# A change to a kernel

A Trainium2 kernel in Tile. Each change is traced through the code before it is run; then its result is given, and at the end why.

## The inputs

From the reference program:

~~~python
D_MODEL = 1024
BATCH = 1
SEQ = 1024
DEPTH = 1
CTX_LEN = 256
GRID_W = 64
CONV_K = 4
NORM_EPS = 1e-6
LRU_W = 1024
LRU_BLOCKS = 8
LRU_BW = LRU_W // LRU_BLOCKS
LRU_C = 8.0
GDN_HEADS = 8
GDN_DK = 128
GDN_DV = 128
GDN_CHUNK = 64
GDN_QKV = 2 * GDN_HEADS * GDN_DK + GDN_HEADS * GDN_DV
GDN_SCALE = GDN_DK ** -0.5
SSD_INNER = 1024
SSD_HEADDIM = 64
SSD_HEADS = SSD_INNER // SSD_HEADDIM
SSD_GROUPS = 2
SSD_STATE = 128
SSD_CHUNK = 128
SSD_XBC = SSD_INNER + 2 * SSD_GROUPS * SSD_STATE
N_BRANCH = 3
BRANCH_W = 1024
N_GROUPS = 4
EXPERTS_PER_GROUP = 8
N_EXPERTS = N_GROUPS * EXPERTS_PER_GROUP
TOP_K = 2
EXPERT_FF = 512
MOE_BLOCK = 128
IN_SIZES = (LRU_W, LRU_W, GDN_QKV, GDN_HEADS * GDN_DV, 2 * GDN_HEADS, 2 * GDN_HEADS,
            SSD_INNER, SSD_XBC, 2 * SSD_HEADS, N_BRANCH * D_MODEL)
IN_WIDTH = sum(IN_SIZES)
kernel_name = "hybrid_lru_gdn_ssd_hmoe_dit"
~~~

The reference program's inputs, by name, type and shape:

~~~text
x: float32 [1, 1024, 1024]
c: float32 [1, 1024]
ctx: float32 [1, 256, 1024]
c_ctx: float32 [1024]
w_mod: float32 [1, 1024, 6144]
b_mod: float32 [1, 6144]
norm1_w: float32 [1, 1024]
norm2_w: float32 [1, 1024]
w_in: float32 [1, 1024, 11840]
lru_conv_w: float32 [1, 4, 1024]
lru_conv_b: float32 [1, 1024]
lru_wa: float32 [1, 2, 8, 128, 128]
lru_ba: float32 [1, 2, 1024]
lru_wi: float32 [1, 2, 8, 128, 128]
lru_bi: float32 [1, 2, 1024]
lru_lambda: float32 [1, 2, 1024]
gdn_conv_w: float32 [1, 4, 3072]
gdn_a_log: float32 [1, 2, 8]
gdn_dt_bias: float32 [1, 2, 8]
gdn_norm_w: float32 [1, 128]
ssd_conv_w: float32 [1, 4, 1536]
ssd_conv_b: float32 [1, 1536]
ssd_a_log: float32 [1, 2, 16]
ssd_dt_bias: float32 [1, 2, 16]
ssd_d: float32 [1, 2, 16]
ssd_norm_w: float32 [1, 1024]
w_branch: float32 [1, 3, 1024, 1024]
w_out: float32 [1, 1024, 1024]
router_group_w: float32 [1, 1024, 4]
router_group_b: float32 [1, 4]
router_expert_w: float32 [1, 1024, 32]
router_expert_b: float32 [1, 32]
expert_w1: float32 [1, 32, 1024, 512]
expert_w3: float32 [1, 32, 1024, 512]
expert_w2: float32 [1, 32, 512, 1024]
final_norm_w: float32 [1024]
~~~

## The kernel

This version passes the check below. Parts that the changes do not touch are left out, as marked.

~~~python
from collections import deque
from contextlib import ExitStack
import numpy as np
import concourse.bacc as bacc
import concourse.bass as bass
import concourse.tile as tile
from concourse import mybir
from concourse.bass_utils import run_bass_kernel_spmd
F32 = mybir.dt.float32
F32R = mybir.dt.float32r
I32 = mybir.dt.int32
U32 = mybir.dt.uint32
# ... lines 13 to 16 left out
DRAM = bass.MemoryType.DRAM
P = 128
D = 1024
KT = D // P
# ... lines 21 to 31 left out
RAWS = 7
WB = 3
# ... lines 34 to 115 left out
CFIRST = True
CM = None
# ... lines 118 to 127 left out
        self.used = {}
# ... lines 129 to 198 left out
    def tile(self, shape, dt, tag=None, name=None, bufs=None):
        kw = {k: v for k, v in (("tag", tag), ("bufs", bufs)) if v}
        t = self.p.tile(shape, dt, name=name, **kw)
        q = self.old.setdefault(tag or name, deque())
        n = bufs or self.kw.get("bufs", 1)
        self.clk.avail[t.tensor.name] = self.clk.used.get(q.popleft(), 0.0) if tag and len(q) == n else self.floor
        q.append(t.tensor.name)
        self.names.append(t.tensor.name)
        return t
# ... lines 208 to 223 left out
class Core:
# ... lines 225 to 232 left out
        self.flags = set()
        self.live = [0, 0]
        self.gates = 0
    def pool(self, name, bufs=1, **kw):
        return self.ctx.enter_context(self.clk.pool(self.tc, name=name, bufs=bufs, **kw))
    def consts(self):
# ... lines 239 to 241 left out
        self.ident = cp.tile([P, P], F32, name="ident")
# ... lines 243 to 279 left out
    def mmblock(self, ps, hi, lo, rhs, n, mid=None, kouter=False, gate=None):
# ... lines 281 to 295 left out
    def run(self, jobs):
        for j in jobs:
# ... lines 298 to 301 left out
            hi, lo = self.ws.get()
# ... lines 303 to 328 left out
    def tick(self, idle=False):
# ... lines 330 to 343 left out
        if idle and not moved and self.post:
            later = [r + m for _, r, m in self.post if r + m > clk.now]
            assert later, "side tasks wait for each other"
            clk.t["tensor"] = min(later) + 1e-6
    def add(self, gen, first=False, margin=None):
        self.post.insert(0 if first else len(self.post), [gen, 0.0, MARGIN if margin is None else margin])
    def wait(self, *flags):
        while not all(f in self.flags for f in flags):
            yield True
    def take(self, pool, tag, n=1):
        while pool.used[tag] + n > pool.bufs[tag]:
            yield True
        pool.used[tag] += n
    def until(self, *flags):
        while not all(f in self.flags for f in flags):
# ... lines 359 to 394 left out
                    ps = self.aux.tile([P, 512], F32, tag="aux", name="pmr")
# ... lines 396 to 405 left out
    def start(self, xp):
# ... lines 407 to 432 left out
        for T in (4, 6):
# ... lines 434 to 452 left out
            ps = self.aux.tile([P, 512], F32, tag="aux", name="pst")[:, :len(xs) * P]
# ... lines 454 to 459 left out
        pt = pm[0]
# ... lines 461 to 470 left out
        def put(ps, h, k, c0, n, col, i):
            tmp = xp.tile([P, 512], F32, tag="tmp", name="tmp", bufs=3)[:, :n]
            hi, lo = [a[:, k, c0:c0 + n] for a in h]
            sc = dict(func=AF.Identity, scale=s1[:, k, col:col + 1], bias=m0[:, k, col:col + 1])
# ... lines 475 to 531 left out
        for _ in self.softplus(self.sp4, nl, lc, [P, 16], "lsp"):
# ... lines 533 to 535 left out
    def lru_conv(self, b, ps, wts):
# ... lines 537 to 541 left out
        yield from self.wait(("lx", b))
# ... lines 543 to 547 left out
        yield from self.wait(("ls", b, 0), ("ls", b, 1))
# ... lines 549 to 553 left out
        yield from self.wait(("ly", b))
# ... lines 555 to 558 left out
    def lru_scan(self, b, d, u, wts, hs):
# ... lines 560 to 568 left out
                pg = self.aux.tile([P, 512], F32, tag="aux", name="psg")
# ... lines 570 to 573 left out
        if b:
            yield from self.wait(("lt", b - 1, d))
        if d:
            yield from self.wait(("lg", b, 0))
# ... lines 578 to 596 left out
        yield from self.wait(("la", b, 1 - d))
# ... lines 598 to 651 left out
    def smalls(self, ps, n, t0, lat):
# ... lines 653 to 662 left out
        for i, v in enumerate(views):
            pa = self.aux.tile([P, 512], F32, tag="aux", name="pa")
# ... lines 665 to 679 left out
        if lat:
            yield from self.wait(("sm", False))
        ts = slice(t0, t0 + nt)
        nc.scalar.activation(out=t["beta"][:, ts, :], in_=raw[:, 0:nt, 0:16], func=AF.Sigmoid)
        for pre, c0, w, r0 in (("g", 16, 16, 0), ("s", 32, 32, 16)):
# ... lines 685 to 694 left out
            nc.vector.tensor_tensor(out=t[pre + "lo"][:, ts, :], in0=gn, in1=hi.bitcast(F32), op=ALU.subtract)
# ... lines 696 to 699 left out
                pc = self.aux.tile([P, 512], F32, tag="aux", name="pc")
# ... lines 701 to 705 left out
            pt = self.aux.tile([P, 512], F32, tag="aux", name="pt")
# ... lines 707 to 736 left out
    def ssd_block(self, b, ps, n, lat, dst, flag):
# ... lines 738 to 741 left out
        chan, tok, col = dst
# ... lines 743 to 757 left out
        if tok is not None:
            for t0 in range(0, n // P, 4):
                m = min(4, n // P - t0)
                yield from self.room()
                pt = self.aux.tile([P, 512], F32, tag="aux", name="ptr")
# ... lines 763 to 779 left out
        ps = self.aux.tile([P, 512], F32, tag="aux", name="pss")
        nc.tensor.matmul(ps, lhsT=bt, rhs=xd.rearrange("p a b -> p (a b)"), start=True, stop=True)
# ... lines 782 to 785 left out
    def ssd_ctx_jobs(self, g):
        ids = [BB + g] + [XB + 4 * g + i for i in range(4)]
        st = {}
        def states():
            yield from self.wait(("sm", False), *[("sc", b) for b in ids])
# ... lines 791 to 799 left out
        def done(b, ps, lat):
            if not st:
                if g:
                    self.until(("sst", 0))
                st["xs"] = self.sc.tile([P, 2, 512], F32, tag="xs", name="xsc")
                st["bt"] = self.sc.tile([P, 2, P], F32, tag="bt", name="btc")
# ... lines 806 to 817 left out
    def ssd_intra(self, g, T, s, t0):
# ... lines 819 to 823 left out
        pc = self.aux.tile([P, 512], F32, tag="aux", name="pcb")
# ... lines 825 to 832 left out
        for q in range(2):
            h0 = 8 * g + 4 * q
            gm = sp.tile([P, 4, 4, P], F32R, tag=f"gm{s}", name="gm")
# ... lines 836 to 844 left out
            pa = self.aux.tile([P, 512], F32, tag="aux", name="parg")
# ... lines 846 to 849 left out
            for h in range(4):
                nc.scalar.activation(out=t1[:, h, :], in_=cb[:, 0, :], func=AF.Copy,
                                     scale=t["ssp"][:, T + 2, h0 + h:h0 + h + 1])
# ... lines 853 to 863 left out
        py = self.aux.tile([P, 512], F32, tag="aux", name="py")
# ... lines 865 to 869 left out
    def ssd_scan(self, g, d, t0):
# ... lines 871 to 873 left out
        st = self.sst[g][d]
        sv = st.rearrange("p (a b) -> p a b", b=64)
        xs, ya = t0["xs"], t0["ya"]
        for k in range(8):
# ... lines 878 to 883 left out
            yield from self.wait(("si", g, T))
            ps = self.aux.tile([P, 512], F32, tag="aux", name="pcs")
# ... lines 886 to 894 left out
                ps = self.aux.tile([P, 512], F32, tag="aux", name="pss")
                nc.tensor.matmul(ps, lhsT=t0["bt"][:, T, :], rhs=xd.rearrange("p a b -> p (a b)"), start=True,
                                 stop=True)
# ... lines 898 to 901 left out
    def ssd_group(self, g, t0):
# ... lines 903 to 909 left out
        yield from self.wait(("ss", g, 0), ("ss", g, 1))
        self.flags.add(("sg", g))
    def ssd_gate(self, b, ps, ya):
# ... lines 913 to 920 left out
        for t0 in (0, 4):
            pt = self.aux.tile([P, 512], F32, tag="aux", name="ptz")
# ... lines 923 to 929 left out
    def ssd_final(self, g, ya):
        nc = self.nc
        sp = self.sp
        yield from self.wait(*[("sz", SZ + 4 * g + c) for c in range(4)])
        ss = sp.tile([P, 8], F32, tag="ss", name="ss")
        for T in range(8):
# ... lines 936 to 941 left out
        for T in range(8):
# ... lines 943 to 946 left out
        for c in range(4):
            yield from self.take(sp, "cv")
            o = sp.tile([P, SEQ], F32, tag="cv", name="o")
            ov = o.rearrange("p (r w) -> p w r", w=GW)
            for t0 in (0, 4):
                pt = self.aux.tile([P, 512], F32, tag="aux", name="pto")
                for i in range(4):
                    nc.tensor.transpose(pt[:, i * P:(i + 1) * P], ya[:, t0 + i, c * P:(c + 1) * P], self.ident)
                nc.scalar.activation(out=ov[:, 8 * t0:8 * t0 + 32, :], in_=pt.rearrange("p (w r) -> p w r", r=ROWS),
                                     func=AF.Copy, scale=self.pp["snw"][:, 4 * g + c:4 * g + c + 1])
                yield
            nc.sync.dma_start(out=self.br[2][4 * g + c], in_=o)
            sp.used["cv"] -= 1
        self.flags.add(("sf", g))
    def ssd_jobs(self, g, n):
# ... lines 962 to 974 left out
        def group():
            yield from self.wait(("sm", True), ("sst", g), *[("sl", b) for b in ids])
            if g:
                yield from self.wait(("sf", g - 1))
            t["ya"] = self.sp.tile([P, 8, 512], F32, tag="ya", name="ya")
            yield from self.ssd_group(g, t)
        def zs(b, ps, lat):
            self.add(self.ssd_gate(b, ps, t["ya"]))
        return [begin] + [(b, "lat", done) for b in ids] + [lambda: self.add(group())] + self.gate_jobs(n) + \
# ... lines 984 to 994 stand in the diff
            b |= dict.fromkeys([n for n in parts if n[0] == "u" or n[2] == "1"], 1)
            b |= {f"{n}{d}": 1 for d in range(2) for n in ("k2", "w", "S")}
        return BufPool(self.clk, tc, "gdn", b)
    def gdn_fixed(self, lat):
        nc = self.nc
        self.Yf = self.gx.tile([P, 2, 8, P], F32, name="Yf")
        nc.vector.memset(self.Yf, 0.0)
        self.tri = self.gx.tile([P, 2, 32], F32, name="tri")
        for q in range(4):
# ... lines 1004 to 1011 stand in the diff
        if n == CTX:
            yield
        self.nc.scalar.activation(out=out, in_=out, func=AF.Silu)
        yield
        self.flags.add(flag)
    def gdn_keys(self, bt, norms=True, keys=True):
        nc = self.nc
        g = self.gd
        yield from self.room()
        pk = self.aux.tile([P, 512], F32, tag="aux", name="pk")
        for e in range(4):
            nc.tensor.transpose(pk[:, e * P:(e + 1) * P], bt.kT(e), self.ident)
        if keys:
            bt.kt = g.tile([P, 4, P], F32, tag="kt", name="kt")
            nc.scalar.activation(out=bt.kt.rearrange("p t c -> p (t c)"), in_=pk, func=AF.Copy)
        if norms:
            jk = g.tile([P, 4, P], F32, tag="jk", name="jk")
            nc.scalar.activation(out=jk.rearrange("p t c -> p (t c)"), in_=pk, func=AF.Square)
            sk = g.tile([P, 4], F32, tag="sm", name="sk")
            nc.vector.tensor_reduce(out=sk, in_=jk, axis=AX.X, op=ALU.add)
            nc.vector.tensor_scalar(out=sk, in0=sk, scalar1=EPS, scalar2=None, op0=ALU.add)
            bt.nr = g.tile([P, 4], F32, tag="sm", name="nr")
            nc.scalar.activation(out=bt.nr, in_=sk, func=AF.Sqrt)
            nc.vector.reciprocal(out=sk, in_=sk)
            bt.D = g.tile([P, 2, 4], F32, tag="D", name="D")
# ... lines 1037 to 1039 left out
    def gdn_values(self, bt):
        nc = self.nc
        g = self.gd
        yield from self.room()
        pv = self.aux.tile([P, 512], F32, tag="aux", name="pv")
        for e in range(4):
            nc.tensor.transpose(pv[:, e * P:(e + 1) * P], bt.vT(e), self.ident)
        bt.vp = g.tile([P, 4, P], F32, tag="vp", name="vp")
        nc.vector.tensor_tensor(out=bt.vp, in0=pv.rearrange("p (t c) -> p t c", c=P),
                                in1=bt.nr.unsqueeze(2).to_broadcast([P, 4, P]), op=ALU.mult)
        yield
    def gdn_decays(self, bt):
        nc = self.nc
        g = self.gd
        pa = yield from self.bank("parg")
        for d in range(2):
            sg = 1 if d == 0 else -1
# ... lines 1057 to 1062 stand in the diff
                                        channel_multiplier=-sg)
# ... lines 1064 to 1075 stand in the diff
                nc.tensor.matmul(pq[:, e, :], lhsT=bt.kT(e), rhs=bt.qT(e), start=True, stop=True)
            bt.at = g.tile([P, 4, P], F32, tag="at", name="at")
            nc.vector.tensor_tensor(out=bt.at, in0=pq, in1=dec, op=ALU.mult)
            yield
        yield from self.room()
        pk = self.aux.tile([P, 4, P], F32, tag="aux", name="pkk")
        for e in range(4):
            nc.tensor.matmul(pk[:, e, :], lhsT=bt.kT(e), rhs=bt.kT(e), start=True, stop=True)
        nc.vector.tensor_tensor(out=dec, in0=pk, in1=dec, op=ALU.mult)
        yield
        yield from self.gdn_blocks(bt, dec)
        if bt.lat:
            yield from self.room()
            pq = self.aux.tile([P, 512], F32, tag="aux", name="pq")
            for e in range(4):
                nc.tensor.transpose(pq[:, e * P:(e + 1) * P], bt.qT(e), self.ident)
            jk = g.tile([P, 4, P], F32, tag="jk", name="jk")
            nc.scalar.activation(out=jk.rearrange("p t c -> p (t c)"), in_=pq, func=AF.Square)
            f = bt.T // 4
            if f == 0:
                bt.t["ssq"] = g.tile([P, 8], F32, tag="ssq", name="ssq")
            nc.vector.tensor_reduce(out=bt.t["ssq"][:, 4 * f:4 * f + 4], in_=jk, axis=AX.X, op=ALU.add)
            yield
    def gdn_blocks(self, bt, A):
# ... lines 1100 to 1102 left out
        if "B" not in bt.t:
            if n and n != 50:
                yield from self.wait(("gbd", n - 1))
            bt.t["B"] = [self.gd.tile(sh, F32, tag=nm, name=nm) for nm, sh in
                         (("Bd", [P, 2, 8, 32]), ("B32", [P, 8, 32]), ("B64", [P, 8, 64]))]
        Bd, B32, B64 = bt.t["B"]
        def put(out, d, r, c):
            nc.vector.tensor_tensor(out=out[r], in0=A[r, :, c], op=ALU.mult,
                                    in1=bt.D[r, d, :].unsqueeze(2).to_broadcast([r.stop - r.start, 4, c.stop - c.start]))
        for d in range(2):
            for q in range(4):
                r = slice(32 * q, 32 * q + 32)
                put(Bd[:, d, es, :], d, r, r)
            yield
        o = Bd[:, :, es, :]
        nc.vector.tensor_tensor(out=o, in0=o, in1=self.tri.unsqueeze(2).to_broadcast([P, 2, 4, 32]), op=ALU.mult)
        for d, a, b in ((0, 0, 1), (0, 2, 3), (1, 1, 0), (1, 3, 2)):
            put(B32[:, es, :], d, slice(32 * a, 32 * a + 32), slice(32 * b, 32 * b + 32))
        yield
        for d in range(2):
            put(B64[:, es, :], d, slice(64 * d, 64 * d + 64), slice(64 - 64 * d, 128 - 64 * d))
        yield
    def gdn_pre(self, bts):
# ... lines 1126 to 1129 left out
        for bt in bts:
            self.add(batch(bt))
        yield from self.wait(*[("ga", bt.id) for bt in bts])
        self.add(self.gdn_inverse(bts))
    def gdn_inverse(self, bts):
        nc = self.nc
        g = self.gd
        aux = self.aux
# ... lines 1138 to 1143 left out
        Bd, B32, B64 = bts[0].t["B"]
        Bo = t("Bo", 32)
# ... lines 1146 to 1172 left out
        Yq = t("Yq", 32)
# ... lines 1174 to 1177 left out
        Zq = t("Zq", 32)
# ... lines 1179 to 1188 left out
        p1 = aux.tile([P, 2, 8, 32], F32, tag="aux", name="p1")
# ... lines 1190 to 1194 left out
        py = aux.tile([P, 2, 8, 32], F32, tag="aux", name="py")
# ... lines 1196 to 1201 left out
        if bts[0].h:
            yield from self.wait(("gop", bts[0].id - 2, 1))
        Yf = self.Yf
        for i, bt in enumerate(bts):
# ... lines 1206 to 1219 left out
        p2 = aux.tile([P, 8, 32], F32, tag="aux", name="p2")
# ... lines 1221 to 1229 left out
        pb = yield from self.bank("po")
        po = pb[:, 0:2 * P].rearrange("p (a b) -> p a b", b=32)
        yield from self.room()
        pz = aux.tile([P, 8, 32], F32, tag="aux", name="pz")
# ... lines 1234 to 1252 left out
        p3 = aux.tile([P, 8, 64], F32, tag="aux", name="p3")
# ... lines 1254 to 1257 left out
        P3 = flat(t("Bq", 32)).rearrange("p (e c) -> p e c", c=64)
        nc.scalar.activation(out=P3, in_=p3, func=AF.Copy)
        yield
        yield from self.room()
        p4 = aux.tile([P, 8, 64], F32, tag="aux", name="p4")
# ... lines 1263 to 1268 left out
        g.used["Bq"] -= 1
        yield
        for bt in bts:
            self.flags.add(("gi", bt.id))
    def gdn_ops(self, bt, d, p, first=False):
        nc = self.nc
        g = self.gd
        W = None
        if not first:
            kg = g.tile([P, 4, P], F32, tag="jk", name="ktg")
            for e in range(4):
                nc.scalar.activation(out=kg[:, e, :], in_=bt.kt[:, e, :], func=AF.Copy, scale=bt.col("ge1", d, e))
            yield
            yield from self.room()
            pw = self.aux.tile([P, 4, P], F32, tag="aux", name="pw")
            for e in range(4):
                nc.tensor.matmul(pw[:, e, :], lhsT=kg[:, e, :], rhs=bt.Yf[:, d, e, :], start=True, stop=True)
            W = g.tile([P, 4, P], F32, tag=f"WT{p}{d}", name="WT")
            nc.scalar.activation(out=W, in_=pw, func=AF.Copy)
            yield
        yield from self.room()
        pu = self.aux.tile([P, 4, P], F32, tag="aux", name="pu")
        for e in range(4):
            nc.tensor.matmul(pu[:, e, :], lhsT=bt.Yf[:, d, e, :], rhs=bt.vp[:, e, :], start=True, stop=True)
        u = g.tile([P, 4, P], F32, tag=f"uD{p}{d}", name="uD")
        for e in range(4):
            nc.scalar.activation(out=u[:, e, :], in_=pu[:, e, :], func=AF.Copy, scale=bt.D[:, d, e:e + 1])
        yield
        bt.op[d] = (W, u)
    def gdn_head_ops(self, h, bts):
        if h > 1:
            yield from self.wait(("gch", h - 2))
        yield from self.wait(("gpre", h))
        for bt in bts:
            yield from self.gdn_keys(bt, norms=False)
        self.flags.add(("gkt", h))
        yield from self.wait(("gb", VB + h), *[("gop", 2 * h - 2, 1)] * (h > 0))
        for bt in bts:
            yield from self.gdn_values(bt)
        self.gd.used["vc"] -= 1
# ... lines 1309 to 1317 stand in the diff
            self.add(block(b, ps))
        def block(b, ps):
            yield from self.take(self.sc, "gv")
            u = self.sc.tile([P, CTX], F32, tag="gv", name="gv")
            yield from self.gdn_block(b - QB, ps, CTX, u, ("gc", b))
            self.nc.sync.dma_start(out=self.kvd[b - KB], in_=u)
            self.sc.used["gv"] -= 1
        return [(x + h, "ctx", done) for h in range(8) for x in (KB, VB)]
    def gdn_ctx_jobs(self):
        bts = {}
        def load(n, hb):
            a = self.gd.tile([P, 4, 2, P], F32, tag=n + "c", name="kvc")
# ... lines 1330 to 1333 left out
        def begin():
            for hb in (0, 4):
                t = {"k": load("k", hb)}
                bts[hb] = [Batch(self, t, False, T, hb, hb // 2 + T) for T in range(2)]
                self.add(pre(hb))
        def pre(hb):
            yield from self.take(self.gd, "vc")
            bts[hb][0].t["v"] = load("v", hb)
            if hb:
                yield from self.wait(("gp", hb - 4))
            yield from self.gdn_pre(bts[hb])
            for bt in bts[hb]:
                yield from self.gdn_values(bt)
            self.gd.used["vc"] -= 1
            self.flags.add(("gp", hb))
            yield from self.wait(*[("gi", bt.id) for bt in bts[hb]])
            for d in range(2):
                if hb:
                    yield from self.wait(("gs", hb - 4, d))
                for k in range(2):
                    yield from self.gdn_ops(bts[hb][k if d == 0 else 1 - k], d, k, k == 0)
                self.add(scan(hb, d))
            self.flags.add(("gop", 100 + hb // 2, 1))
        def scan(hb, d):
            nc, g = self.nc, self.gd
            S = g.tile([P, 4, P], F32, tag=f"S{d}", name="Sc")
            for k in range(2):
                bt = bts[hb][k if d == 0 else 1 - k]
                W, w = bt.op[d]
                k2 = g.tile([P, 4, P], F32, tag=f"k2{d}", name="k2")
                for e in range(4):
                    nc.scalar.activation(out=k2[:, e, :], in_=bt.kt[:, e, :], func=AF.Copy, scale=bt.col("ge2", d, e))
                if k:
                    yield
                    yield from self.room()
                    pw = self.aux.tile([P, 4, P], F32, tag="aux", name="pws")
                    for e in range(4):
                        nc.tensor.matmul(pw[:, e, :], lhsT=W[:, e, :], rhs=S[:, e, :], start=True, stop=True)
                    u, w = w, g.tile([P, 4, P], F32, tag=f"w{d}", name="w")
                    for e in range(4):
                        nc.vector.scalar_tensor_tensor(out=w[:, e, :], in0=pw[:, e, :], scalar=bt.D[:, d, e:e + 1],
                                                       in1=u[:, e, :], op0=ALU.mult, op1=ALU.add)
                yield
                yield from self.room()
                ps = self.aux.tile([P, 4, P], F32, tag="aux", name="pds")
                for e in range(4):
                    nc.tensor.matmul(ps[:, e, :], lhsT=k2[:, e, :], rhs=w[:, e, :], start=True, stop=True)
                if k == 0:
                    nc.vector.tensor_copy(out=S, in_=ps)
                else:
                    for e in range(4):
                        nc.vector.scalar_tensor_tensor(out=S[:, e, :], in0=S[:, e, :], scalar=bt.col("ge3", d, e),
                                                       in1=ps[:, e, :], op0=ALU.mult, op1=ALU.add)
                yield
            nc.scalar.dma_start(out=self.sgd[hb:hb + 4, d].rearrange("h p c -> p h c"), in_=S)
            self.flags.add(("gs", hb, d))
        return [begin]
    def gdn_chain(self, h, bts, og):
        nc = self.nc
        g = self.gd
        if h > 1:
            yield from self.wait(("gch", h - 2))
        st = [g.tile([P, P], F32, tag="S", name="S") for _ in range(2)]
        for d in range(2):
            nc.sync.dma_start(out=st[d], in_=self.sgd[h, d])
# ... lines 1399 to 1451 stand in the diff
        g = self.gd
        def part(x, c):
# ... lines 1454 to 1460 stand in the diff
            ms = g.tile([P, 4], F32, tag="ms", name="ms")
            nc.vector.tensor_reduce(out=ms, in_=jk, axis=AX.X, op=ALU.add)
            nc.vector.tensor_scalar(out=ms, in0=ms, scalar1=1.0 / P, scalar2=EPS * EPS * P, op0=ALU.mult, op1=ALU.add)
            m2 = ms.rearrange("p (q c) -> p q c", c=2)
            nc.vector.scalar_tensor_tensor(out=m2, in0=part(bts[0].t["ssq"], 2), scalar=EPS * P, in1=m2, op0=ALU.mult,
# ... lines 1466 to 1472 stand in the diff
            yield from self.room()
            pt = self.aux.tile([P, 512], F32, tag="aux", name="pot")
            for i in range(4):
                nc.tensor.transpose(pt[:, i * P:(i + 1) * P], o[:, i, :], self.ident)
            self.flags.add(("go", h, f))
            zv = part(zs[h], 256)
            nc.vector.scalar_tensor_tensor(out=zv, in0=pt.rearrange("p (q c) -> p q c", c=256), scalar=self.pp["gnw"],
                                           in1=zv, op0=ALU.mult, op1=ALU.mult)
# ... lines 1481 to 1483 left out
    def gdn_jobs(self, n):
        zs, bts = {}, {}
        def begin(h):
            if h > 2 and not LAZYK:
                self.until(("gch", h - 3))
            t = {}
            bts[h] = [Batch(self, t, True, 4 * f, h, 2 * h + f) for f in range(2)]
            self.add(pre(h))
            self.add(self.gdn_head_ops(h, bts[h]))
        def done(b, ps, lat):
            w, h = divmod(b - QB, 8)
# ... lines 1495 to 1502 stand in the diff
                yield from self.take(self.gd, "vc")
            t[n] = self.gd.tile([P, SEQ], F32, tag="vc" if w == 2 else n, name=n + "T")
            yield from self.gdn_block(b - QB, ps, SEQ, t[n], ("gb", b))
        def pre(h):
            if h:
                yield from self.wait(("gpre", h - 1))
            yield from self.wait(("gb", KB + h))
            yield from self.gdn_pre(bts[h])
# ... lines 1511 to 1515 left out
        def zblock(h, ps):
            if h:
                yield from self.wait(("gh", h - 1))
            zs[h] = z = self.gd.tile([P, SEQ], F32, tag="gz", name="gz")
            self.nc.scalar.activation(out=z, in_=ps, func=AF.Silu)
            self.give(ps)
            self.flags.add(("gz", h))
        def head(h):
            og = {}
            self.add(self.gdn_chain(h, bts[h], og), CFIRST, CM)
            self.add(self.gdn_out(h, bts[h], og, zs), OFIRST)
# ... lines 1527 to 1534 left out
    def split(self, hi, lo, src, scale=1.0):
        nc = self.nc
        nc.scalar.activation(out=hi, in_=src, func=AF.Copy, scale=scale)
        if scale == 1.0:
            self.cnt += 1
            eng = nc.gpsimd if self.cnt % 3 == 0 else nc.vector
            eng.tensor_tensor(out=lo, in0=src, in1=hi.bitcast(F32), op=ALU.subtract)
        else:
            nc.vector.scalar_tensor_tensor(out=lo, in0=src, scalar=scale, in1=hi.bitcast(F32), op0=ALU.mult,
                                           op1=ALU.subtract)
# ... lines 1545 to 1547 left out
    def stage(self, pool, dst, src):
        raw = pool.tile([P, SEQ], F32, tag="st", name="st", bufs=2)
# ... lines 1550 to 1556 left out
    def merge(self, cur):
# ... lines 1558 to 1562 left out
        for k in range(3):
            nx = []
            for j in range(KT):
                hi, lo = self.ws.get()
# ... lines 1567 to 1592 left out
    def out_proj(self, acc):
# ... lines 1594 to 1613 left out
            xt = mg.tile([P, D], F32, tag="st", name="xt", bufs=2)
# ... lines 1615 to 1627 left out
        def router(T, h):
            hT = mg.tile([P, KT, P], F32, tag="hT", name="hT", bufs=1)
            for f in range(2):
                pt = self.aux.tile([P, 512], F32, tag="aux", name="pth")
# ... lines 1632 to 1635 left out
            pl = self.aux.tile([P, 512], F32, tag="aux", name="pl")
# ... lines 1637 to 1640 left out
            pr = self.aux.tile([P, 512], F32, tag="aux", name="plt")
            nc.tensor.transpose(pr[:, 0:36], lt, self.ident[0:36, 0:36])
            nc.vector.tensor_tensor(out=self.lg[:, T, :], in0=pr[:, 0:36], in1=rb, op=ALU.add)
        for T in range(8):
# ... lines 1645 to 1712 left out
        for T in range(n):
# ... lines 1714 to 1733 left out
    def route(self, rp):
# ... lines 1735 to 1742 left out
        pl = self.aux.tile([P, 512], F32, tag="aux", name="ple")
        pt = self.aux.tile([P, 512], F32, tag="aux", name="ptot")
# ... lines 1745 to 1769 left out
        one, ov, sc, col, dbl, ob, nx = [t([32], x) for x in ("one", "ov", "sc", "col", "dbl", "ob", "nx")]
# ... lines 1771 to 1782 left out
        col = ab[:, 0]
# ... lines 1784 to 1798 left out
        px = self.aux.tile([P, 512], F32, tag="aux", name="pidx")
# ... lines 1800 to 1825 left out
        pe = self.aux.tile([P, 512], F32, tag="aux", name="pexp")
# ... lines 1827 to 1842 left out
    def xsplit(self, xg, n):
# ... lines 1844 to 1846 left out
        lo = pool.tile([P, n, P], F32R, tag=f"xl{n}", name="xl", bufs=2)
        for f in range(n // 4):
            pt = self.pst.tile([P, 512], F32, tag="pst", name="pst")
# ... lines 1850 to 1859 left out
    def wsplit(self, raw, pool_lo):
# ... lines 1861 to 1863 left out
        lo = self.ep.tile([P, 2048], F32R, tag="wl", name="wl", bufs=WB)
# ... lines 1865 to 1874 left out
        for _ in range(2):
# ... lines 1876 to 1894 left out
    def expert_down(self, st, xs, cols, last=False):
        nc = self.nc
        ps = [[self.psh.tile([P, FF], F32, tag="bank", name="psy", bufs=6) for _ in range(2)] for _ in xs]
# ... lines 1898 to 1907 left out
        for y, col in zip(ps, cols):
# ... lines 1909 to 1953 left out
    def experts(self, st):
# ... lines 1955 to 1959 left out
        def take(v):
            x = []
            for _ in vis[v]:
                i = self.taken
                self.taken += 1
                x.append(self.xsplit(self.xg[i % 2], 8))
                if todo:
                    g = todo.popleft()
                    self.xgather(g, self.idx[:, seq[g]:seq[g] + 1])
            return x
# ... lines 1970 to 1974 left out
        for e in range(NE + 1):
            gx = [self.xsplit(a, 4) for a in g] if e else None
# ... lines 1977 to 1980 left out
            if e:
                self.expert_down(st, gx, [self.dst[:, c:c + 1] for c in vis[e - 1]], e == NE)
# ... lines 1983 to 1997 left out
    def combine(self, out):
# ... lines 1999 to 2001 left out
        for T in range(8):
            if T < RAWS:
                y.append(self.ep.tile([P, 2, D], F32, tag="raw", name="y", bufs=RAWS))
            else:
                y.append(self.ep.tile([P, 2, D], F32, tag="wh", name="y", bufs=WB))
            nc.sync.dma_start(out=y[T], in_=ys[T * P:(T + 1) * P])
        ss = self.x2p.tile([P, 8, 2], F32, name="fss")
        def weigh(T):
            nc.scalar.activation(out=y[T][:, 0, :], in_=y[T][:, 0, :], func=AF.Copy, scale=self.wt[:, 0, T:T + 1])
            nc.vector.scalar_tensor_tensor(out=y[T][:, 0, :], in0=y[T][:, 1, :], scalar=self.wt[:, 1, T:T + 1],
                                           in1=y[T][:, 0, :], op0=ALU.mult, op1=ALU.add)
        def add(T):
            x2 = self.x2[:, T, :]
            eng = nc.vector if T == 7 else nc.gpsimd
            eng.tensor_tensor(out=x2, in0=x2, in1=y[T][:, 0, :], op=ALU.add)
            nc.scalar.activation(out=y[T][:, 1, :], in_=x2, func=AF.Square, accum_out=ss[:, T, 0:1])
# ... lines 2018 to 2024 left out
                if 0 <= T < 8:
                    f(T)
def build(tc, io, out=None, stages=("lru", "ssd", "gdn", "moe"), dbg=None):
    with ExitStack() as ctx:
        c = Core(tc, io, ctx)
        with tc.manual_schedule():
            c.consts()
            dr = c.pool("dram", space=DRAM)
# ... lines 2033 to 2038 stand in the diff
            c.h2 = dr.tile([SEQ, D], F32, name="h2")
            c.ys = dr.tile([2 * SEQ, D], F32, name="ys")
            phase1(c, tc, io, stages)
            if "moe" in stages:
                phase2(c, tc, io, out)
            if dbg:
                dbg(c)
G = {"mix": [0,1,2,2,2,2,2,2,2,2,2,2,2,2,1,0], "lru": 4, "gc": 6, "ssd": [2, 2, 0],
     "gdn": [0, 0, 0, 0, 0, 0, 1, 4, 3]}
def phase1(c, tc, io, stages):
    J = {"sm": c.small_job(), "lru": [], "gc": [], "ssd": [], "gdn": []}
# ... lines 2050 to 2065 left out
    order = [j for n in ("sm", "lru", "gc", "ssd", "gdn", "tail") for j in J[n] if not callable(j)]
    srcs = [io["w_in"][b] for b, _, _ in order]
# ... lines 2068 to 2070 left out
    with c.clk.pool(tc, name="w", bufs=1, side="right") as c.wp, ExitStack() as psum, ExitStack() as right:
        c.ppool = psum.enter_context(c.clk.pool(tc, name="pj", bufs=2, space=PSUM))
        c.aux = Banks(c, psum.enter_context(c.clk.pool(tc, name="aux", bufs=1, space=PSUM)), 4)
        with c.clk.pool(tc, name="hl", bufs=1) as hlp:
            c.hl = (hlp.tile([P, KT, SEQ], F32R, name="hhi"), hlp.tile([P, KT, SEQ], F32R, name="hlo"))
            with c.clk.pool(tc, name="sm", bufs=1) as c.sm:
                with c.clk.pool(tc, name="hc", bufs=1) as hcp:
                    c.hc = (hcp.tile([P, KT, CTX], F32R, name="chi"), hcp.tile([P, KT, CTX], F32R, name="clo"))
                    c.ws = WBlocks(c, srcs)
                    with ExitStack() as c.sqs:
                        c.sq = c.sqs.enter_context(c.clk.pool(tc, name="sq", bufs=1, side="right"))
                        with c.clk.pool(tc, name="st0", bufs=1, side="right") as xp:
                            c.start(xp)
                            c.run(J["sm"])
                        with c.clk.pool(tc, name="lru", bufs=2) as c.lp, BufPool(c.clk, tc, "ssc", SSC_BUFS) as c.sc, \
                                c.clk.pool(tc, name="wx", bufs=1) as wx:
                            c.ws.extra(wx, sum(not callable(j) for j in J["sm"] + J["lru"]))
                            c.run(J["lru"])
                            c.drain()
                with c.clk.pool(tc, name="gp", bufs=2) as c.gp, c.clk.pool(tc, name="gx", bufs=1) as c.gx, \
                        c.gdn_pool(tc, False) as c.gd:
# ... lines 2092 to 2094 left out
                        c.drain()
                with c.clk.pool(tc, name="gp", bufs=2) as c.gp, BufPool(c.clk, tc, "ssd", SSD_BUFS) as c.sp:
                    c.run(J["ssd"])
                    c.drain()
            with c.clk.pool(tc, name="gx", bufs=1) as c.gx, c.gdn_pool(tc, True) as c.gd:
                c.gp = Shared(c.gd, "jk")
                if "gdn" in stages:
                    c.gdn_fixed(True)
# ... lines 2103 to 2109 stand in the diff
                cur = []
                if "moe" in stages:
                    c.add(c.stage_branch(0, cur))
                c.run(J["tail"])
                c.drain()
        if "moe" not in stages:
            return
        c.x2p = c.pool("x2p")
# ... lines 2118 to 2121 left out
def phase2(c, tc, io, out):
    with ExitStack() as ctx:
# ... lines 2124 to 2127 left out
        st = c.expert_stream()
# ... lines 2129 to 2133 left out
        with c.clk.pool(tc, name="pst", bufs=2, space=PSUM) as c.pst, \
                c.clk.pool(tc, name="psh", bufs=1, space=PSUM) as c.psh, c.clk.pool(tc, name="eq", bufs=1) as c.eq:
            c.experts(st)
        c.combine(out)
class Batch:
    def __init__(self, core, t, lat, T, h, i):
        self.c, self.t, self.lat, self.T, self.h = core, t, lat, T, h
# ... lines 2141 to 2146 left out
    def qT(self, e):
        return self.t["q"][:, self.cols(e)]
# ... lines 2149 to 2155 left out
    def col(self, name, d, e):
        a = self.c.t[name]
        if self.lat:
            return a[:, 2 + self.T + e, 8 * d + self.h:8 * d + self.h + 1]
        return a[:, self.T, 8 * d + self.h + e:8 * d + self.h + e + 1]
# ... lines 2161 to 2164 left out
        self.free = RAWS
# ... lines 2166 to 2192 left out
class WBlocks:
# ... lines 2194 to 2199 left out
        self.free = {"raw": [(core.wp, "raw")], "w": [(core.wp, "0"), (core.wp, "1")]}
# ... lines 2201 to 2206 left out
        for i, (p, _) in enumerate(f):
# ... lines 2208 to 2210 left out
    def fill(self, steps=100):
        nc = self.c.nc
        more = True
        while more:
            more = False
            if self.raw and steps:
# ... lines 2217 to 2219 left out
                if w:
                    hi, lo = [w[0].tile([P, KT, P], F32R, tag=x + w[1], name=x, bufs=1) for x in ("whi", "wlo")]
# ... lines 2222 to 2243 left out
        hi, lo, self.cur = self.out.popleft()
        self.fill()
        return hi, lo
class Banks:
# ... lines 2248 to 2250 left out
        self.held = [False] * n
    def nfree(self):
        return self.held.count(False)
    def free_at(self):
        used = self.c.clk.used
        return min(used.get(n, 0.0) for n, h in zip(self.name, self.held) if not h)
    def tile(self, shape, dt, tag, name, hold=False):
        used = self.c.clk.used
        i = min((i for i, h in enumerate(self.held) if not h), key=lambda i: used.get(self.name[i], 0.0))
        ps = self.pool.tile(shape, dt, tag=f"{tag}{i}", name=name)
        self.name[i] = ps.tensor.name
        self.held[i] = hold
        return ps
    def hold(self, name):
        return self.tile([P, 512], F32, "aux", name, True)
    def free(self, ps):
        self.held[self.name.index(ps.tensor.name)] = False
# ... lines 2268 to 2270 left out
        self.bufs = bufs
        self.used = dict.fromkeys(bufs, 0)
# ... lines 2273 to 2277 left out
    def tile(self, shape, dt, tag, name, bufs=None):
        return self.p.tile(shape, dt, tag=tag, name=name, bufs=bufs or self.bufs[tag])
# ... lines 2280 to 2282 left out
    def tile(self, shape, dt, tag, name):
        return self.p.tile(shape, dt, tag=self.tag, name=name)
# ... lines 2285 to 2300 left out
~~~

## The check

Each version is built for the chip and then run in the instruction-level simulator with its race detector on. The run must end, and the outputs must be finite and agree with the reference within bounds. A version can fail by a data race, a semaphore race, a deadlock, NaN or inf, wrong values, a read of memory that it has not written, or a refusal by the build. The simulator fills memory that was never written with NaN and refuses most reads of bytes that still belong to an earlier tile. Tile gives a tile its slot at its first write; tiles of one tag take their slots in the order in which the code first writes them, while other ready work may be reordered; a deadlock over slots is found when the kernel is built.

## Change 1, to the kernel above

~~~diff
--- before.py
+++ after.py
@@ -984,11 +984,11 @@
             [lambda: self.until(("sg", g))] + [(SZ + 4 * g + i, "lat", zs) for i in range(4)] + \
             [lambda: self.add(self.ssd_final(g, t["ya"]))]
     def gdn_pool(self, tc, lat):
-        b = {"D": 8, "sm": 8, "dec": 2, "gm": 2, "vc": 1, "Bd": 1, "B32": 2, "B64": 2, "jk": 2} | dict.fromkeys(("Bq", "Bo", "Yq", "Zq"), 1)
+        b = {"D": 8, "sm": 8, "dec": 2, "gm": 1, "vc": 1, "Bd": 1, "B32": 2, "B64": 2, "jk": 2} | dict.fromkeys(("Bq", "Bo", "Yq", "Zq"), 1)
         parts = [f"{n}{p}{d}" for n in ("WT", "uD") for p in range(2) for d in range(2)]
         if lat:
-            b |= {"kt": 4, "vp": 2, "k": 2, "q": 3, "at": 6, "o": 3, "ms": 2, "ssq": 4, "S": 4, "gz": 1}
-            b |= dict.fromkeys(parts, 1)
+            b |= {"kt": 4, "vp": 2, "k": 2, "q": 2, "at": 5, "o": 3, "ms": 2, "ssq": 4, "S": 4, "gz": 1}
+            b |= dict.fromkeys(parts, 1) | dict.fromkeys([f"qs{p}{d}" for p in range(2) for d in range(2)], 1)
             b |= {f"{n}{d}": 1 for d in range(2) for n in ("k2", "am", "w")}
         else:
             b |= {"kt": 4, "vp": 4, "kc": 2}
@@ -1004,8 +1004,13 @@
             r = slice(32 * q, 32 * q + 32)
             nc.scalar.dma_start(out=self.tri[r], in_=self.io["masks"][r, 3:5, r])
         if lat:
-            self.chb = self.aux.hold("ch")
-            self.ch = self.chb.rearrange("p (d a b) -> p d a b", a=2, b=P)
+            self.chb = [self.aux.hold("ch") for _ in range(2)]
+            self.ch = [b.rearrange("p (a b) -> p a b", b=P) for b in self.chb]
+            pt = self.aux.tile([P, 512], F32, tag="aux", name="pe1")
+            nc.tensor.transpose(pt[:, 0:P], self.t["ge1"][:, 2:10, :].rearrange("p t c -> p (t c)"), self.ident)
+            e = self.gx.tile([P, P], F32, name="e1r")
+            nc.scalar.activation(out=e, in_=pt[:, 0:P], func=AF.Copy, scale=-1.0)
+            nc.sync.dma_start(out=self.e1d, in_=e)
     def gdn_block(self, cb, ps, n, out, flag):
         yield from self.conv(out, ps[:, :n], self.pp["gcw"][:, 4 * cb:4 * cb + 4], None, n)
         self.give(ps)
@@ -1057,6 +1062,7 @@
             for i, nm in enumerate(("ghi", "glo")):
                 src = bt.sel(nm, d)
                 src = src.bitcast(F32) if i == 0 else src
+                yield from self.take(g, "gm")
                 gm = g.tile([P, 4, P], F32R, tag="gm", name="gm")
                 nc.gpsimd.affine_select(out=gm, in_=src.unsqueeze(2).to_broadcast([P, 4, P]),
                                         pattern=[[0, 4], [sg, P]], compare_op=ALU.is_ge, fill=0.0, base=0,
@@ -1064,12 +1070,14 @@
                 yield
                 nc.tensor.matmul(pa, lhsT=self.mr[:, d, :], rhs=gm.rearrange("p a b -> p (a b)"),
                                  start=(d == 0 and i == 0), stop=(d == 1 and i == 1))
+                g.used["gm"] -= 1
         dec = g.tile([P, 4, P], F32, tag="dec", name="dec")
         nc.scalar.activation(out=dec.rearrange("p a b -> p (a b)"), in_=pa, func=AF.Exp)
         self.aux.free(pa)
         yield
         if bt.lat:
             yield from self.wait(("gb", QB + bt.h))
+            yield from self.take(g, "at")
             yield from self.room()
             pq = self.aux.tile([P, 4, P], F32, tag="aux", name="pqk")
             for e in range(4):
@@ -1309,9 +1317,20 @@
         yield from self.wait(*[("gi", bt.id) for bt in bts])
         for p in range(2):
             if h:
-                yield from self.wait(*([("gch", h - 1)] if p else [("gk3", h - 1, d) for d in range(2)]))
+                yield from self.wait(*([("gch", h - 1)] if p else [("gk3", h - 1)]))
+            qs = [self.gd.tile([P, 4, P], F32, tag=f"qs{p}{d}", name="qs") for d in range(2)]
+            e1 = self.e1d.rearrange("(t c) p -> t c p", c=16)
             for d in range(2):
-                yield from self.gdn_ops(bts[d if p == 0 else 1 - d], d, p)
+                f = d if p == 0 else 1 - d
+                self.nc.sync.dma_start(out=qs[d], in_=e1[4 * f:4 * f + 4, 8 * d + h, :].unsqueeze(0).to_broadcast([P, 4, P]))
+            yield
+            for d in range(2):
+                bt = bts[d if p == 0 else 1 - d]
+                yield from self.gdn_ops(bt, d, p)
+                self.nc.vector.tensor_tensor(out=qs[d].rearrange("p t c -> p (t c)"), in0=qs[d].rearrange("p t c -> p (t c)"),
+                                             in1=bt.t["q"][:, bt.T * P:(bt.T + 4) * P], op=ALU.mult)
+                bt.op[d] += (qs[d],)
+            yield
             self.flags.add(("gop", 2 * h, p))
     def gdn_ctx_proj(self):
         def done(b, ps, lat):
@@ -1399,53 +1418,50 @@
         if h:
             yield from self.wait(("gch", h - 1))
         yield from self.wait(("gop", 2 * h, 0))
-        seen = set()
-        def out(T):
-            f = int(2 <= T < 6)
+        pa, pb = self.ch
+        for k in range(8):
+            if k == 2 and h:
+                yield from self.wait(("go", h - 1, 0))
+            if k == 4:
+                yield from self.wait(("gop", 2 * h, 1))
+            lo = min(k, 7 - k)
+            f = lo // 2
             if f not in og:
                 og[f] = g.tile([P, 4, P], F32, tag="o", name="o")
-            return og[f][:, T - 2 if f else T % 4, :]
-        def scan(d):
-            S = st[d]
-            ps, po = [self.ch[:, d, i, :] for i in range(2)]
-            for k in range(8):
+            o = og[f][:, 1:3, :] if lo % 2 else og[f][:, 0:4:3, :]
+            sc = []
+            for d in range(2):
                 T = 7 - k if d else k
-                if k == 2 and h:
-                    yield from self.wait(("go", h - 1, 0))
-                if k == 4:
-                    yield from self.wait(("gop", 2 * h, 1))
-                bt, e, o, first = bts[T // 4], T % 4, out(T), T not in seen
-                seen.add(T)
-                W, u = bt.op[d]
-                nc.tensor.matmul(ps, lhsT=W[:, e, :], rhs=S, start=True, stop=True)
-                nc.tensor.matmul(po, lhsT=bt.qT(e), rhs=S, start=True, stop=True)
-                k2, am, w = [g.tile([P, P], F32, tag=f"{n}{d}", name=n) for n in ("k2", "am", "w")]
+                bt, e = bts[T // 4], T % 4
+                nc.tensor.matmul(pa[:, d, :], lhsT=bt.op[d][0][:, e, :], rhs=st[d], start=True, stop=True)
+                sc.append((d, T, bt, e, [g.tile([P, P], F32, tag=f"{n}{d}", name=n) for n in ("k2", "am", "w")]))
+            for d, T, bt, e, (k2, am, w) in sc:
                 nc.scalar.activation(out=k2, in_=bt.kt[:, e, :], func=AF.Copy, scale=bt.col("ge2", d, e))
                 sg = 1 if d == 0 else -1
                 nc.gpsimd.affine_select(out=am, in_=bt.at[:, e, :], pattern=[[sg, P]], compare_op=ALU.is_ge, fill=0.0,
                                         base=0, channel_multiplier=-sg)
-                nc.vector.scalar_tensor_tensor(out=w, in0=ps, scalar=bt.D[:, d, e:e + 1], in1=u[:, e, :], op0=ALU.mult,
-                                               op1=ALU.add)
-                ne1 = bt.col("ge1", d, e)
-                if first:
-                    nc.scalar.activation(out=o, in_=po, func=AF.Copy, scale=ne1)
-                else:
-                    nc.vector.scalar_tensor_tensor(out=o, in0=po, scalar=ne1, in1=o, op0=ALU.mult, op1=ALU.add)
-                yield
-                nc.tensor.matmul(ps, lhsT=k2, rhs=w, start=True, stop=True)
-                nc.tensor.matmul(po, lhsT=am, rhs=w, start=True, stop=True)
-                nc.vector.scalar_tensor_tensor(out=S, in0=S, scalar=bt.col("ge3", d, e), in1=ps, op0=ALU.mult,
-                                               op1=ALU.add)
-                nc.vector.tensor_tensor(out=o, in0=o, in1=po, op=ALU.subtract)
-                yield
-                if k == 3:
-                    self.flags.add(("gk3", h, d))
-                if k == 5:
-                    self.flags.add(("gmid", h, d))
-            self.flags.add(("gsc", h, d))
-        self.add(scan(1), CFIRST, CM)
-        yield from scan(0)
-        yield from self.wait(("gsc", h, 1))
+                nc.vector.scalar_tensor_tensor(out=w, in0=pa[:, d, :], scalar=bt.D[:, d, e:e + 1],
+                                               in1=bt.op[d][1][:, e, :], op0=ALU.mult, op1=ALU.add)
+            yield
+            for d, T, bt, e, (k2, am, w) in sc:
+                nc.tensor.matmul(pa[:, 2 + d, :], lhsT=k2, rhs=w, start=True, stop=True)
+            for d, T, bt, e, (k2, am, w) in sc:
+                i = int(T > 3)
+                nc.tensor.matmul(pb[:, i, :], lhsT=bt.op[d][2][:, e, :], rhs=st[d], start=True, stop=False)
+                nc.tensor.matmul(pb[:, i, :], lhsT=am, rhs=w, start=False, stop=True)
+            for d, T, bt, e, _ in sc:
+                nc.vector.scalar_tensor_tensor(out=st[d], in0=st[d], scalar=bt.col("ge3", d, e), in1=pa[:, 2 + d, :],
+                                               op0=ALU.mult, op1=ALU.add)
+            if k < 4:
+                nc.scalar.activation(out=o, in_=pb[:, 0:2, :], func=AF.Copy)
+            else:
+                nc.vector.tensor_tensor(out=o, in0=o, in1=pb[:, 0:2, :], op=ALU.add)
+            yield
+            if k == 3:
+                self.flags.add(("gk3", h))
+            if k == 5:
+                self.flags.add(("gmid", h))
+        g.used["at"] -= 2
         self.flags.add(("gch", h))
     def gdn_out(self, h, bts, og, zs):
         nc = self.nc
@@ -1454,7 +1470,7 @@
             x = x.rearrange("p (q c) -> p q c", c=c)
             return x[:, 1:3, :] if f else x[:, 0:4:3, :]
         for f in (1, 0):
-            yield from self.wait(*([("gmid", h, 0), ("gmid", h, 1)] if f else [("gch", h)]))
+            yield from self.wait(*([("gmid", h)] if f else [("gch", h)]))
             o = og[f]
             jk = g.tile([P, 4, P], F32, tag="jk", name="jk")
             nc.scalar.activation(out=jk, in_=o, func=AF.Square)
@@ -1466,7 +1482,6 @@
                                            op1=ALU.add)
             nc.scalar.activation(out=ms, in_=ms, func=AF.Sqrt)
             nc.vector.reciprocal(out=ms, in_=ms)
-            nc.vector.tensor_scalar(out=ms, in0=ms, scalar1=-1.0, scalar2=None, op0=ALU.mult)
             nc.vector.tensor_tensor(out=o, in0=o, in1=ms.unsqueeze(2).to_broadcast([P, 4, P]), op=ALU.mult)
             yield
             yield from self.wait(("gz", h))
@@ -1495,8 +1510,8 @@
             self.add(block(b, ps, w, h, bts[h][0].t))
         def block(b, ps, w, h, t):
             n = ("q", "k", "v")[w]
-            if w == 0 and h > 2:
-                yield from self.wait(("gch", h - 3))
+            if w == 0 and h > 1:
+                yield from self.wait(("gop", 2 * h - 4, 1))
             if w == 1 and h > 1:
                 yield from self.wait(("gkt", h - 2))
             if w == 2:
@@ -2033,6 +2048,7 @@
             c.br = [dr.tile([KT, P, SEQ], F32, name=f"br{i}") for i in range(3)]
             c.gate = dr.tile([24, P, SEQ], F32, name="gate")
             c.kvd = dr.tile([16, P, CTX], F32, name="kvd")
+            c.e1d = dr.tile([P, P], F32, name="e1d")
             c.sgd = dr.tile([8, 2, P, P], F32, name="sgd")
             c.modrow = dr.tile([4, D], F32, name="modrow")
             c.x2d = dr.tile([SEQ, D], F32, name="x2d")
@@ -2103,7 +2119,8 @@
                 c.run(J["gdn"])
                 c.drain()
                 if "gdn" in stages:
-                    c.aux.free(c.chb)
+                    for b in c.chb:
+                        c.aux.free(b)
             if "moe" in stages:
                 c.ma = right.enter_context(c.clk.pool(tc, name="ma", bufs=1, side="right"))
             with c.clk.pool(tc, name="gp", bufs=2) as c.gp, c.clk.pool(tc, name="st", bufs=1) as c.mg:
~~~

### Trace

1. Inventory.
   - `gdn_pool`: "gm" 2→1, "q" 3→2, "at" 6→5, and new tags `qs00..qs11`, one buffer each.
   - `gdn_fixed`: two held PSUM banks instead of one; `ge1` is transposed, negated into `e1r` (gx), and sent by DMA to DRAM `e1d`.
   - `gdn_decays`: counted takes on "gm" and "at".
   - `gdn_head_ops`: waits ("gk3", h-1), loads `qs` from `e1d`, multiplies by q, appends to `bt.op[d]`.
   - `gdn_chain`: both directions in one generator, banks `pa` and `pb`, new flag names.
   - `gdn_out`: one gmid flag, negation removed. `block`: new guard for q.
   - `build`/`phase1`: `e1d` allocated, two banks freed.

2. Space. One aux/po bank is [P,512] F32 = 2 KiB. PSUM stays at pj 2 × 2 + aux 4 = 8 banks, since `hold` takes an existing aux bank. SBUF in the latent pool: gm −2048, q −4096, at −2048, qs +4 × 2048 = +8192, net 0; `e1r` adds 512 B. The full total cannot be formed, and the growth is small.

3. Who writes `e1d`? `gdn_fixed(True)` transposes `ge1[:, 2:10, :]`, 8 × 16 = 128 columns, giving row 16t+c and column p. `ge1` is still readable in this stage because `bt.col("ge1", d, e)` in `gdn_ops` reads it there. The activation copies PSUM to SBUF, and the DMA writes a tile of the DRAM pool, so Tile tracks the later reads. The transpose operands are F32 with an F32 identity and output. The write precedes all reads in the code.

4. Index of the read: `e1[4*f:4*f+4, 8*d+h, :]`. `col` reads `a[:, 2+T+e, 8d+h]` with T = 4f; with the slice starting at 2, row t = 4f+e agrees. Broadcast to [P,4,P] it gives token c of tile e on all partitions, which matches q with channels on partitions and tokens in columns. The q slice `bt.T*P:(bt.T+4)*P` is 512 columns. The body of `cols` is left out, but q is [P, SEQ] and the four tiles start at T. The source has a zero step, which a DMA source may have.

5. Sign. Old: o = ge1·(qS) − am·w, then ms multiplied by −1. New: `scale=-1.0` on ge1, o = (−ge1)·qS + am·w, no negation. These are the same value. W and w still use ge1 unchanged.

6. Loop by hand. k=0: lo=0, f=0, slots 0 and 3; d=0 has T=0, i=0, d=1 has T=7, i=1. Old indices were T%4 = 0 and 3, which agrees. k=1: slots 1,2 for T=1,6 (old 1 and 6%4=2). k=3: f=1, slots 1,2 for T=3,4 (old T−2). k=4: lo=3, f=1; d=0 has T=4, i=1, slot 2; d=1 has T=3, i=0, slot 1. k=7: f=0, slots 0,3; T=7 to i=1, T=0 to i=0. The first visit (k<4) copies, the second adds. No slot is read before written.

7. PSUM bits. Does a start in `pb[:, i]` destroy the other column's sum? The Trainium skill page on PSUM says a first matmul clears bits over the whole bank. In `pb` each pair is start=True/stop=False then start=False/stop=True back to back on PE with no yield, so pair 0 is closed before pair 1 starts; only bits are cleared, so its data stay. In `pa` all four are single matmuls. Could DVE read `pa[:,0]` during the PE write of `pa[:,1]`? Tile serializes two engines on one bank.

8. State order. The `pb` matmul reads `st[d]` before the DVE update in the same trip, as the old `po` did; the next `pa` matmul reads the updated state. That leaves no swapped version. DVE operands: one PSUM input each, the other in SBUF. affine_select touches SBUF only.

9. qs lifetime. `qs0d` of head h+1 is created after gk3(h), set past the k=3 yield, where p=0 operands are last used (T 0..3 for d=0, 7..4 for d=1). `qs1d` comes after gch(h). The chain reads p=1 operands from k=4, behind ("gop", 2h, 1), set after the append. The p=0 ones stand behind ("gop", 2h, 0).

10. q with two slots. Readers are now pqk and the ssq transposes in decays, and the qs multiply, all traced before ("gop", 2(h−2), 1) for head h−2. Block h waits exactly that flag, so the old slot's last reader is already in the code. Could it hang? That flag needs gch(h−3), as before, plus inverse and K, V of head h−2, which themselves need only heads ≤ h−2. The job order is left out; nothing printed puts V of h−2 behind Q of h.

11. "at" with five. Heads h and h+1 hold 4, the first batch of h+2 holds 1, and its second waits until gch(h) gives back 2. Chain h needs gop(h), go(h−1,0), and gz; none depends on h+2. The waiting batch holds one of two `dec` slots and has already freed `parg`, so the dec user before it can finish. The last `at` read is at k=7, ahead of `g.used["at"] -= 2`. This closes.

12. "gm" with one. Take, write, yield, matmul, release: the holder waits on nothing else between. A second batch may hold a bank while waiting, yet the first always moves. The latent and ctx pools both have the tag.

13. Banks. Two held leave two. `parg` in decays and `po` in the inverse are also held. If both were granted, `Banks.tile` would have none left for `pz`. The condition is in `bank`, which is left out; visible `nfree` indicates it counts free banks. With one of two granted, each printed user needs one unheld bank, consumed before its yield. No failure is shown.

14. o tiles and flags. Tag "o" has 3: at k=0 of head h, two of h−1 plus one; at k=2 the wait for ("go", h-1, 0) precedes the fourth. gmid after k=5: f=1 got its last add at k=5 (lo=2), and k=6,7 touch f=0 only. `gdn_out` waits ("gmid", h), the new name, and "gsc" waits went with their setter. k2, am, w have one slot each, and their last readers are in the same trip.

15. Weighing. Indices, signs, accumulation groups and slot guards all close. The riskiest new access is the two-slot q, closed by `yield from self.wait(("gop", 2 * h - 4, 1))`; the residual doubt is the unprinted bank-grant rule with two free banks. The forecast is a pass.

Verdict before the run: it passes the check (chance of passing: 80 in 100).

### Result

The version passed the check. It also gave the right result on a Trainium2 chip.

## Why change 1 passed

A near version deadlocked:

~~~text
DeadlockException: Deadlock detected!
Tile qs_10810 (needed by I-10812, InstDMACopy from kernel.py::215) is waiting for a slot of tag 'qs10' of pool 'gdn' (bufs=1); all of that tag's slots are held by qs_10099.
Tile am_10748 (needed by I-10755, InstTensorScalarAffineSelect from kernel.py::215) is waiting for a slot of tag 'am0' of pool 'gdn' (bufs=1); all of that tag's slots are held by am_10660.
Tile pw_10672 (needed by I-10673, InstMatmult from kernel.py::215) is waiting for a slot of tag 'aux3' of pool 'aux' (bufs=1); all of that tag's slots are held by pqk_10601.
If the tiles on a line above must be live at the same time, raise bufs= for their tag or give some of them another tag.
[cut]
~~~

From that version to this one:

~~~diff
--- before.py
+++ after.py
@@ -1078,9 +1078,9 @@
         if bt.lat:
             yield from self.wait(("gb", QB + bt.h))
+            yield from self.take(g, "at")
             yield from self.room()
             pq = self.aux.tile([P, 4, P], F32, tag="aux", name="pqk")
             for e in range(4):
                 nc.tensor.matmul(pq[:, e, :], lhsT=bt.kT(e), rhs=bt.qT(e), start=True, stop=True)
-            yield from self.take(g, "at")
             bt.at = g.tile([P, 4, P], F32, tag="at", name="at")
             nc.vector.tensor_tensor(out=bt.at, in0=pq, in1=dec, op=ALU.mult)
~~~

The likeliest place to break was the counted wait on "at", because it parks a generator that is also about to use a PSUM bank. Here `yield from self.take(g, "at")` stands before `yield from self.room()`. The `pqk` matmuls and their reader `nc.vector.tensor_tensor(out=bt.at, in0=pq, in1=dec, op=ALU.mult)` are then written with no yield between them.

The near version had the take between the matmuls and that reader. `Banks.tile` picks among banks whose `held` is false, and `pqk` is taken without hold. Another generator could therefore be given the same bank while `pqk` still lacked its reader. The message shows this: `pw_10672` waits for 'aux3', held by `pqk_10601`.

Likely closing of the cycle: `pw` belongs to `gdn_ops`, which makes W for a chain, and "at" is given back only by `g.used["at"] -= 2` at a chain's end. The reader stands later in the code than that release. The 'am0' and 'qs10' lines look like the chain and the next operands caught behind it; the cut message does not print every link.

The rule comes from code and message together: an unheld bank must get its last reader before its generator yields, if another generator could be given the same bank meanwhile and the reader would then stand behind work that needs that bank. The chip run was right as well.

The trace in hindsight. Step 13 came closest to deciding it with "needs one unheld bank, consumed before its yield", which is true of `pqk` only because the take precedes its allocation. Step 11 followed the "at" count (4 held, 1 more, 2 given back) and the freed `parg`, but did not say that the place of the take relative to the `pqk` matmuls matters, so the central risk closed only in part. Step 2 lacked a full space total, step 4 the body of `cols`, step 10 the job order, and step 13 the bodies of `bank` and `room`. The passing result settles those doubts for this build: it fits, the values are right, and two unheld banks suffice.

To carry over. When a counted wait is added to a generator that uses unheld rotating PSUM banks, check that no yield falls between a bank's first write and its last reader, above all where the counter is released by work that may itself need that bank.
